# A change to a kernel

A Trainium2 kernel in Tile for eight cores. Each change is traced through the code before it is run; then its result is given, and at the end why.

## The inputs

From the reference program:

~~~python
D_MODEL = 1024
BATCH = 1
SEQ = 256
DEPTH = 2
DEC_BATCH = 1
DEC_SEQ = 256
PAST_LEN = 128
BRANCH_WIDTH = 512
N_BRANCHES = 5
DIFF_HEADS = 4
DIFF_HEAD_DIM = 64
DIFF_V_DIM = 128
PARTIAL_ROPE_DIM = DIFF_HEAD_DIM // 4
ROPE_THETA = 500000.0
SC_KERNEL = 3
CONF_KERNEL = 31
MLA_HEADS = 4
MLA_NOPE = 64
MLA_ROPE = 32
MLA_V = 128
MLA_Q_RANK = 256
MLA_KV_RANK = 128
MLA_ROPE_THETA = 10000.0
MEM_HEADS = 4
MEM_HEAD_DIM = 128
N_MEM = 256
Q_BLOCK = 128
EPS = 1e-6
IN_SPLITS = (
    DIFF_HEADS * 2 * DIFF_HEAD_DIM, DIFF_HEADS * 2 * DIFF_HEAD_DIM, DIFF_HEADS * DIFF_V_DIM, BRANCH_WIDTH,
    BRANCH_WIDTH, BRANCH_WIDTH, BRANCH_WIDTH, BRANCH_WIDTH,
    2 * BRANCH_WIDTH, BRANCH_WIDTH,
    MLA_Q_RANK, MLA_KV_RANK, MLA_ROPE, BRANCH_WIDTH,
    MEM_HEADS * MEM_HEAD_DIM, BRANCH_WIDTH,
    N_BRANCHES * D_MODEL,
)
IN_COLS = sum(IN_SPLITS)
kernel_name = "hybrid_parallel_gated_encoder"
_drawn_inputs = setup_float32
def setup_float32(seed: int = 0) -> dict:
    key = jax.random.key(0)
    ks = jax.random.split(key, 32)
    f32 = jnp.float32
    n = lambda k, shape, s=1.0: (jax.random.normal(k, shape, f32) * s)
    gain = lambda k, shape: 1.0 + 0.02 * jax.random.normal(k, shape, f32)
    return {
        "x_prompt": n(ks[0], (BATCH, SEQ, D_MODEL)),
        "x_sample": n(ks[1], (DEC_BATCH, DEC_SEQ, D_MODEL)),
        "mem_prompt": n(ks[2], (BATCH, N_MEM, D_MODEL)),
        "mem_sample": n(ks[3], (DEC_BATCH, N_MEM, D_MODEL)),
        "norm_pre": gain(ks[4], (DEPTH, D_MODEL)),
        "w_in": n(ks[5], (DEPTH, D_MODEL, IN_COLS), D_MODEL ** -0.5),
        "diff_lambda": n(ks[6], (DEPTH, 4, DIFF_HEAD_DIM), 0.1),
        "diff_subln": gain(ks[7], (DEPTH, DIFF_V_DIM)),
        "sconv_w": n(ks[8], (DEPTH, SC_KERNEL, BRANCH_WIDTH), SC_KERNEL ** -0.5),
        "conf_dw_w": n(ks[9], (DEPTH, CONF_KERNEL, BRANCH_WIDTH), CONF_KERNEL ** -0.5),
        "conf_dw_b": n(ks[10], (DEPTH, BRANCH_WIDTH), 0.02),
        "conf_ln_g": gain(ks[11], (DEPTH, BRANCH_WIDTH)),
        "conf_ln_b": n(ks[12], (DEPTH, BRANCH_WIDTH), 0.02),
        "mla_q_norm": gain(ks[13], (DEPTH, MLA_Q_RANK)),
        "mla_w_uq": n(ks[14], (DEPTH, MLA_Q_RANK, MLA_HEADS * (MLA_NOPE + MLA_ROPE)), MLA_Q_RANK ** -0.5),
        "mla_kv_norm": gain(ks[15], (DEPTH, MLA_KV_RANK)),
        "mla_w_ukv": n(ks[16], (DEPTH, MLA_KV_RANK, MLA_HEADS * (MLA_NOPE + MLA_V)), MLA_KV_RANK ** -0.5),
        "mem_norm": gain(ks[17], (DEPTH, D_MODEL)),
        "mem_w_kv": n(ks[18], (DEPTH, D_MODEL, 2 * MEM_HEADS * MEM_HEAD_DIM), D_MODEL ** -0.5),
        "w_branch": n(ks[19], (DEPTH, N_BRANCHES, BRANCH_WIDTH, D_MODEL), BRANCH_WIDTH ** -0.5),
        "w_out": n(ks[20], (DEPTH, D_MODEL, D_MODEL), D_MODEL ** -0.5),
        "norm_post": gain(ks[21], (DEPTH, D_MODEL)),
    }
def setup_float32(seed=0):
    import zlib
    import numpy as np
    out = dict(_drawn_inputs(seed))
    spreads = {}
    factors = {'diff_subln': 11.534,
     'conf_dw_b': 2.847,
     'conf_ln_g': 14.619,
     'conf_ln_b': 30.85,
     'mla_q_norm': 8.0,
     'mla_kv_norm': 8.0,
     'mem_norm': 8.0}
    for name, (base, spread) in spreads.items():
        noise = np.random.default_rng([zlib.crc32(name.encode()), seed]).standard_normal(out[name].shape)
        drawn = base * np.exp(spread * noise) if base else spread * noise
        out[name] = __import__('jax').numpy.asarray(drawn.astype(out[name].dtype))
    for name, factor in factors.items():
        out[name] = (out[name] * factor).astype(out[name].dtype)
    return out
def setup_inputs():
    return {k: jnp.asarray(v).astype(jnp.bfloat16) for k, v in setup_float32(0).items()}
~~~

## The kernel

This version passes the check below. Parts that the changes do not touch are left out, as marked.

~~~python
import math
from contextlib import ExitStack
import numpy as np
import concourse.bass as bass
from concourse import mybir
from concourse.kernels.custom_comms.operand import DstId, remote_transfer
from concourse.kernels.custom_comms.subchip_allgather import plan
from concourse.libnrt import PhysicalAddress, get_dma_mask_from_physical, logical_to_physical_core_id
BF = mybir.dt.bfloat16
HF = mybir.dt.float16
F32 = mybir.dt.float32
AF = mybir.ActivationFunctionType
ALU = mybir.AluOpType
AX = mybir.AxisListType
P = 128
T = 256
D = 1024
EPS = 1e-6
GROUP = [list(range(8))]
(A_Q, A_K, A_V, A_Z, B_B, B_C, B_X, B_Z, C_A, C_B, C_Z, D_CQ, D_CKV, D_KR, D_Z, E_Q, E_Z, GATES) = (
    0, 512, 1024, 1536, 2048, 2560, 3072, 3584, 4096, 4608, 5120, 5632, 5888, 6016, 6048, 6560, 7072, 7584)
def input_shard_spec():
    return {}
def _rope_consts():
    pos = np.arange(T, dtype=np.float32)
    def tab(rd, theta):
        inv = np.float32(theta) ** (-(np.arange(0, rd, 2, dtype=np.float32) / rd))
        ang = pos[:, None] * inv[None, :]
        return np.cos(ang).T, np.sin(ang).T
    def fill(cm, sm, r, base, rd, theta):
        c, s = tab(rd, theta)
        h = rd // 2
        for d in range(h):
            cm[base + d] = c[d]
            cm[base + h + d] = c[d]
            sm[base + d] = s[d]
            sm[base + h + d] = s[d]
            r[base + d, base + h + d] = -1.0
            r[base + h + d, base + d] = 1.0
# ... lines 40 to 44 left out
    eye = np.eye(P, dtype=np.float32)
    gsum = (np.arange(P)[:, None] % 32 == np.arange(P)[None, :] % 32).astype(np.float32) / D
    return (np.concatenate([eye, gsum], axis=1).astype(np.float16),
            np.concatenate([rd_.T, rm.T, cd, sd, cm, sm], axis=1).astype(np.float16))
def kernel(tc, ins, outs):
    with ExitStack() as es:
        kernel = _Kernel(tc, ins, outs, es)
        with tc.manual_schedule():
            kernel.run()
class _Kernel:
    DOUBLE = ("ga", "gb", "bc", "bx")
    def __init__(self, tc, ins, outs, es):
        self.tc, self.ins, self.outs, self.nc = tc, ins, outs, tc.nc
# ... lines 58 to 63 left out
        self.wk = es.enter_context(tc.sbuf_pool(name="wk", bufs=2))
# ... lines 65 to 73 left out
    def load_x(self, pre):
        x = self.cst.tile([P, 2, 2, T], BF, name=f"own_{pre}")
        for t in range(2):
            for j, n in enumerate(("prompt", "sample")):
                src = self.ins[f"{pre}_{n}"][0].rearrange("(t r i) c -> t r i c", t=2, r=4)[t][bass.ds(self.q, 1)]
                self.nc.sync.dma_start(out=x[:, j, t, :], in_=src.rearrange("o i (g c) -> (o g) i c", g=4))
        return x
    def mine(self, x):
        return x[:, bass.ds(self.st, 1), :, :].rearrange("p a t c -> p (a t) c")
    def load_gain(self):
        self.rows = self.cst.tile([64, 2, P], BF, name="rows")
        self.nc.sync.dma_start(out=self.rows[0:8], in_=self.ins["norm_pre"].rearrange("l (k c) -> k l c", c=P))
    def load_first(self):
        ins, rows = self.ins, self.rows
        qs = bass.ds(self.q * P, P)
        for out, src in ((rows[8:39], ins["conf_dw_w"].rearrange("l k c -> k l c")[:, :, qs]),
                         (rows[39:42], ins["sconv_w"].rearrange("l k c -> k l c")[:, :, qs]),
                         (rows[42:44], ins["mla_q_norm"].rearrange("l (k c) -> k l c", c=P)),
                         (rows[44:45], ins["mla_kv_norm"].rearrange("l (o c) -> o l c", o=1))):
            self.nc.sync.dma_start(out=out, in_=src)
    def small_loads(self):
        ins, cst = self.ins, self.cst
        qs = bass.ds(self.q * P, P)
        one = lambda ap: ap.rearrange("l (o c) -> o l c", o=1)
        self.rowz = cst.tile([4, 2, P], BF, name="rowz")
        self.gp = cst.tile([P, 2, T], BF, name="gp")
        self.dl = cst.tile([P, 2, 4 * 64], BF, name="dl")
# ... lines 101 to 110 left out
        for g in range(4):
            todo.append((self.gp[32 * g:32 * g + 32], ins["norm_post"][:, g * T:(g + 1) * T].partition_broadcast(32)))
        for out, src in todo:
            yield self.nc.sync.dma_start(out=out, in_=src)
    def hold(self, ap):
        n = self.nheld = getattr(self, "nheld", -1) + 1
        if n == 0:
            self.token = self.cst.tile([1, 128], BF, name="token")
        self.nc.sync.dma_start(out=self.token[0:1, n:n + 1], in_=ap if ap.dtype == BF else ap.bitcast(BF))
    def prep_gain(self, li):
        nc = self.nc
        ps = self.pt.tile([P, 8, P], BF, name="tr")
        nc.tensor.transpose(ps[:, 0, 0:8], self.rows[0:8, li, :], self.identb[0:8, 0:8])
        g = self.cst.tile([P, 8], F32, name=f"gn{li}")
        nc.vector.tensor_copy(g[:], ps[:, 0, 0:8])
        self.S[li]["gn"] = g
    def wload(self, li, key, src, shape, cols):
        t = self.w1.tile(shape, BF, name=f"w{key}", bufs=2 if key in self.DOUBLE else 1)
        self.W[li][key] = t
        self.paced(t, src.rearrange("(k p) c -> p k c", p=P)[:, :, cols])
    def paced(self, t, src):
        if t.shape[1] < 4 and t.shape[2] < T:
            self.nc.sync.dma_start(out=t[:], in_=src)
            return
        big = t.shape[1] == 8 or not self.skipped
        self.skipped = not big
        if big and len(self.flight) >= 3:
            self.hold(self.flight[-3][0:1, 0, 0:1])
        self.nc.sync.dma_start(out=t[:], in_=src)
        self.flight.append(t)
        next(self.smalls, None)
    def load_win(self, li, *names):
        cols = dict(ga=C_A, gb=C_B, bc=B_C, bx=B_X, aq=A_Q, ak=A_K, av=A_V, bb=B_B, bz=B_Z, eq=E_Q, cz=C_Z, az=A_Z, dz=D_Z, ez=E_Z)
        for n in names:
            self.wload(li, n, self.ins["w_in"][li], [P, 8, P], bass.ds(self.q * P + cols[n], P))
    def load_latent(self, li):
        self.wload(li, "cq", self.ins["w_in"][li], [P, 8, 416], slice(D_CQ, D_CQ + 416))
    def load_heads(self, li):
        self.wload(li, "uq", self.ins["mla_w_uq"][li], [P, 2, 96], bass.ds(self.q * 96, 96))
        self.wload(li, "ukv", self.ins["mla_w_ukv"][li], [P, 1, 192], bass.ds(self.q * 192, 192))
    def load_mem_w(self, li):
        for key, c in (("mk", 0), ("mv", 512)):
            self.wload(li, key, self.ins["mem_w_kv"][li], [P, 8, P], bass.ds(self.q * P + c, P))
    def load_gates(self, li, *which):
        for i in which:
            self.wload(li, f"g{i}", self.ins["w_in"][li], [P, 8, T], bass.ds(self.q * T + GATES + i * D, T))
    def load_late(self, li):
        self.load_gates(li, 4, 1, 0, 3, 2)
        for i in (1, 0, 3, 2, 4):
            self.wload(li, f"b{i}", self.ins["w_branch"][li][i], [P, 4, T], bass.ds(self.q * T, T))
        t = self.w1.tile([P, 2, D], BF, name="wo")
        self.W[li]["o"] = t
        self.paced(t, self.ins["w_out"][li][bass.ds(self.q * T, T), :].rearrange("(m p) c -> p m c", p=P))
    def rsqrt(self, out, ss, scale):
        nc, (n, m) = self.nc, out.shape
        v = self.sm.tile([P, m], F32, name=f"rv{m}")
        if scale == 1.0:
            nc.vector.tensor_scalar(out=v[0:n], in0=ss, scalar1=EPS, scalar2=None, op0=ALU.add)
        else:
            nc.vector.tensor_scalar(out=v[0:n], in0=ss, scalar1=scale, scalar2=EPS, op0=ALU.mult, op1=ALU.add)
        nc.gpsimd.tensor_tensor(out=out, in0=v[0:n], in1=self.mhalf[0:n, 0:m], op=ALU.pow)
    def row_ss(self, xs, scale):
        nc, n = self.nc, len(xs)
        ss = self.sm.tile([P, n], F32, name=f"rowss{n}")
        for t, x in enumerate(xs):
            jk = self.wk.tile([P, T], BF, name="rowjk", tag="junk")
            if t == 1:
                nc.vector.scalar_tensor_tensor(out=jk[:], in0=x, scalar=scale * scale, in1=x, op0=ALU.mult, op1=ALU.mult,
                                               accum_out=ss[:, t:t + 1])
                continue
            nc.scalar.activation(out=jk[:], in_=x, func=AF.Square, scale=scale, accum_out=ss[:, t:t + 1])
        return ss
    def row_r(self, ss):
        nc, n = self.nc, ss.shape[1]
        st = self.pt.tile([P, 512], F32, name="st", tag="tr")
        nc.tensor.matmul(st[:, 0:n], lhsT=self.gsum[:], rhs=ss[:], start=True, stop=True)
        r = self.sm.tile([P, n], F32, name=f"rowr{n}", bufs=3)
        self.rsqrt(r[:], st[:, 0:n], 1.0)
        return r
    def row_rms(self, xs, scale):
        return self.row_r(self.row_ss(xs, scale))
    def rows_hb(self, x, r):
        hb = self.wk.tile([P, T], HF, name="hb")
        self.nc.vector.tensor_scalar(out=hb[:], in0=x, scalar1=r, scalar2=None, op0=ALU.mult)
        return hb
    def rows_T(self, hb, pairs):
        nc = self.nc
        ps = self.pt.tile([P, 8, P], HF, name="tr")
        for j in range(2):
            nc.tensor.transpose(ps[:, j, :], hb[:, j * P:(j + 1) * P], self.ident)
        for dst, gain in pairs:
            nc.vector.tensor_tensor(out=dst.rearrange("p (g j) i -> p j g i", j=2),
                                    in0=ps[:, 0:2, :].rearrange("p j (g i) -> p j g i", g=4),
                                    in1=gain.rearrange("p (g j) -> p j g", j=2).unsqueeze(3).to_broadcast([P, 2, 4, 32]), op=ALU.mult)
    def prep_first(self, li):
        nc, cst, sl = self.nc, self.cst, self.S[li]
        ps = self.pt.tile([P, 8, P], BF, name="tr")
        nc.tensor.transpose(ps[:, 0, 0:45], self.rows[0:45, li, :], self.identb[0:45, 0:45])
        cv = cst.tile([P, 45], F32, name=f"cv{li}")
        nc.vector.tensor_copy(cv[:], ps[:, 0, 0:45])
        cvd = cst.tile([P, 34], BF, name=f"cvd{li}")
        nc.vector.tensor_scalar_mul(cvd[:, 0:31], cv[:, 8:39], 0.5)
        nc.vector.tensor_copy(cvd[:, 31:34], cv[:, 39:42])
        cvf = cst.tile([P, 34], F32, name=f"cvf{li}")
        nc.vector.tensor_copy(cvf[:], cvd[:])
        sl.update(gl=cv[:, 42:45], dg=cst.tile([P, 34, P], BF, name="dg", bufs=1), cvd=cvd, cvf=cvf)
    def prep_small(self, li):
        nc, cst, sl = self.nc, self.cst, self.S[li]
        ps = self.pt.tile([P, 8, P], BF, name="tr")
        nc.tensor.transpose(ps[:, 0, 0:4], self.rowz[:, li, :], self.identb[0:4, 0:4])
        lam0 = 0.8 - 0.6 * math.exp(-0.3 * li)
        dv = cst.tile([P, 4], F32, name=f"dv{li}")
        nc.vector.tensor_scalar_mul(dv[:, 0:1], ps[:, 0, 3:4], (1.0 - lam0) * 0.5)
        nc.vector.tensor_scalar_mul(dv[:, 1:3], ps[:, 0, 1:3], 0.5)
        nc.vector.tensor_copy(dv[:, 3:4], ps[:, 0, 0:1])
        sl.update(dv=dv)
    def prep_post(self):
        for li in range(2):
            gph = self.cst.tile([P, T], BF, name=f"gph{li}")
            self.nc.vector.tensor_scalar_mul(gph[:], self.gp[:, li, :], 0.5)
            self.S[li]["gph"] = gph
    def diag_act(self, li, a, b):
        sl = self.S[li]
        for j in range(a, b):
            self.nc.scalar.activation(out=sl["dg"][:, j, :], in_=self.identb, func=AF.Copy, scale=sl["cvf"][:, j:j + 1])
    def diag(self, li, a, b, eng=None):
        sl = self.S[li]
        (eng or self.nc.gpsimd).tensor_tensor(out=sl["dg"][:, a:b, :], in0=self.identb.unsqueeze(1).to_broadcast([P, b - a, P]),
                                              in1=sl["cvd"][:, a:b].unsqueeze(2).to_broadcast([P, b - a, P]), op=ALU.mult)
    def prep_lam(self, li):
        nc, sm, sl = self.nc, self.sm, self.S[li]
        lam0 = 0.8 - 0.6 * math.exp(-0.3 * li)
        dl = self.dl[:, li, :].rearrange("p (a b) -> p a b", a=4)
        j = sm.tile([P, 64], F32, name="dlj")
        acc = sm.tile([P, 2], F32, name="dla")
        for a in range(2):
            nc.vector.scalar_tensor_tensor(out=j[:], in0=dl[:, 2 * a], scalar=1.0, in1=dl[:, 2 * a + 1],
                                           op0=ALU.mult, op1=ALU.mult, accum_out=acc[:, a:a + 1])
        ex = sm.tile([P, 2], F32, name="dle")
        nc.scalar.activation(out=ex[:], in_=acc[:], func=AF.Exp)
        lam = self.cst.tile([P, 1], F32, name=f"lam{li}")
        nc.vector.tensor_sub(lam[:], ex[:, 0:1], ex[:, 1:2])
        nc.vector.tensor_scalar_add(lam[:], lam[:], lam0)
        sl["lam"] = lam
    def proj(self, w, rhs, o):
        for k in range(8):
            self.nc.tensor.matmul(o, lhsT=w[:, k, :], rhs=rhs(k), start=(k == 0), stop=(k == 7))
    def projT(self, w, rhs):
        ps = self.pp.tile([P, 512], F32, name="pj")
        o = ps[:, 0:T]
        self.proj(w, rhs, o)
        return o
    def tokmajor(self, lhs, rhs_of_k, nk, name):
        nc = self.nc
        ps = self.pp.tile([P, 512], F32, name="pj")
        for t in range(2):
            for k in range(nk):
                nc.tensor.matmul(ps[:, t * P:(t + 1) * P], lhsT=lhs(k, t), rhs=rhs_of_k(k), start=(k == 0), stop=(k == nk - 1))
        v = self.wk.tile([P, 2, P], HF, name=name, bufs=1)
        nc.scalar.copy(out=v[:].rearrange("p a b -> p (a b)"), in_=ps[:, 0:2 * P])
        return v
    def rope_mm(self, raw, n, rot):
        rp = self.pa.tile([P, 2, T], F32, name="at")
        self.nc.tensor.matmul(rp[0:n].rearrange("p a b -> p (a b)"), lhsT=rot[0:n, 0:n],
                              rhs=raw[0:n].rearrange("p a b -> p (a b)"), start=True, stop=True)
        return rp
    def rope_dve(self, raw, rp, n, cos, sin):
        nc = self.nc
        o = self.wk.tile([P, 2, T], HF, name="qk", bufs=1)
        t1 = self.wk.tile([P, 2, T], HF, name="qkt", bufs=1)
        bc = lambda tab: tab[0:n].unsqueeze(1).to_broadcast([n, 2, T])
        nc.vector.tensor_tensor(out=o[0:n], in0=raw[0:n], in1=bc(cos), op=ALU.mult)
        nc.vector.tensor_tensor(out=t1[0:n], in0=rp[0:n], in1=bc(sin), op=ALU.mult)
        nc.vector.tensor_tensor(out=o[0:n], in0=o[0:n], in1=t1[0:n], op=ALU.add)
        return o
    def recip(self, ssum):
        r = self.sm.tile([P, 2], F32, name="rs", bufs=4)
        self.nc.vector.reciprocal(r[:], ssum[:])
        return r
    def normed(self, p, r):
        pn = self.wk.tile([P, 2, T], HF, name="pn")
        for t in range(2):
            self.nc.vector.tensor_scalar(out=pn[:, t, :], in0=p[:, t, :], scalar1=r[:, t:t + 1], scalar2=None, op0=ALU.mult)
        return pn
    def scores(self, qT, kT, scale):
        nc = self.nc
        sp = self.pa.tile([P, 2, T], F32, name="at")
        for t in range(2):
            nc.tensor.matmul(sp[:, t, :], lhsT=qT[:, t * P:(t + 1) * P], rhs=kT, start=True, stop=True)
        m = self.sm.tile([P, 2], F32, name="m")
        nc.vector.reduce_max(m[:], sp[:], axis=AX.X)
        nm = self.sm.tile([P, 2], F32, name="nm")
        nc.vector.tensor_scalar_mul(nm[:], m[:], -scale)
        p = self.wk.tile([P, 2, T], HF, name="p", bufs=3)
        ssum = self.sm.tile([P, 2], F32, name="ssum", bufs=4)
        for t in range(2):
            nc.scalar.activation(out=p[:, t, :], in_=sp[:, t, :], func=AF.Exp, bias=nm[:, t:t + 1], scale=scale,
                                 accum_out=ssum[:, t:t + 1])
        return p, ssum
    def transp(self, a):
        nc = self.nc
        ps = self.pt.tile([P, 8, P], HF, name="tr")
        for t in range(2):
            for kt in range(2):
                nc.tensor.transpose(ps[:, kt * 2 + t, :], a[:, t, kt * P:(kt + 1) * P], self.ident)
        o = self.wk.tile([P, 2, T], HF, name="aT")
        nc.scalar.copy(out=o[:].rearrange("p a b -> p (a b)"), in_=ps[:, 0:4, :].rearrange("p a b -> p (a b)"))
        return o
    def silu2(self, li, name, hT):
        return self.silu2_tail(name, self.projT(self.W[li][name], hT))
    def silu2_tail(self, name, ps):
        nc = self.nc
        th = self.wk.tile([P, T], BF, name="th")
        nc.scalar.activation(out=th[:], in_=ps, func=AF.Tanh, scale=0.5)
        o = self.wk.tile([P, T], BF, name=f"s2{name}", bufs=1)
        nc.vector.scalar_tensor_tensor(out=o[:], in0=th[:], scalar=1.0, in1=ps, op0=ALU.add, op1=ALU.mult)
        return o
    def to(self, phys):
        pa = PhysicalAddress.from_phys(phys)
        return [DstId(rid=pa.rid, pnc=pa.pnc)]
    def sent(self, src):
        self.unread.append(src)
        return self.done
    def settle(self):
        if self.unread:
            self.cc.wait_inc(self.done, 16 * len(self.unread), acquire_for_writing=self.unread, block_collective=True)
        self.unread = []
    def send4(self, cc, slot, dst, src, sem):
        done = self.sent(src)
        for arm in self.tc.SwitchCoreId([mybir.EngineType.Pool], n=128):
            me = plan(4, arm.node_id_4 & 1)[arm.pa.phys]
            cc.remote_dma_fused([remote_transfer(dst_ids=self.to(w.dst), dma_engine_mask=w.engines, remote_sem=sem.sem,
                                                 src=src, dst=slot(me.rank)) for w in me.writes], local_sem=done)
        cc.wait_inc(sem, 16, acquire=[dst], expected_ns=2200)
    def scatter4(self, cc, dst, src, sem):
        for arm in self.tc.SwitchCoreId([mybir.EngineType.Pool], n=128):
# ... lines 347 to 349 left out
            for w in me.writes:
                rd = pl[w.dst].rank
                engines = [e for e in range(16) if w.engines >> e & 1]
                for g in range(4):
                    transfers.append(remote_transfer(
                        dst_ids=self.to(w.dst), dma_engine_mask=1 << engines[g], remote_sem=sem.sem,
                        src=src[32 * rd:32 * rd + 32, g * T:(g + 1) * T], dst=dst[32 * g:32 * g + 32, me.rank, :]))
            cc.remote_dma_fused(transfers)
        cc.wait_inc(sem, 16, acquire=[dst], expected_ns=2200)
    def send_rank0(self, cc, dst, src, sem):
        for arm in self.tc.SwitchCoreId([mybir.EngineType.Pool], n=128):
            r8 = arm.logical % 8
            p0 = logical_to_physical_core_id(arm.logical - r8, arm.node_id_4 & 1, trn_type="TRN2")
            mask = get_dma_mask_from_physical(arm.pa.phys, p0)
            engines = [e for e in range(16) if mask >> e & 1][:8]
            st, r = r8 // 4, r8 % 4
            cc.remote_dma_fused([remote_transfer(
                dst_ids=self.to(p0), dma_engine_mask=(1 << engines[2 * g]) | (1 << engines[2 * g + 1]), remote_sem=sem.sem,
                src=src[32 * g:32 * g + 32, :], dst=dst[32 * r:32 * r + 32, st, g * T:(g + 1) * T]) for g in range(4)])
            if r8 == 0:
                cc.wait_inc(sem, 64, acquire=[dst], expected_ns=2200)
    def run(self):
        nc, tc, cst, ev = self.nc, self.tc, self.cst, self.ev
        c1, c2 = _rope_consts()
        self.evf = [ev.tile([P, 2, D], BF, name=f"evf{t}") for t in range(2)]
        self.mhalf = cst.tile([P, 8], F32, name="mhalf")
        nc.vector.memset(self.mhalf[:], -0.5)
        self.ones = cst.tile([P, 1], BF, name="ones")
# ... lines 378 to 380 left out
        idn = cst.tile([P, 2 * P], HF, name="idn")
        nc.scalar.dma_start(out=idn[:], in_=nc.inline_tensor(c1, name="kident")[:])
        self.ident = idn[:, 0:P]
        warm = cst.tile([P, 1], F32, name="warm")
# ... lines 385 to 388 left out
        table = cst.tile([P, 2 * P + 4 * T], HF, name="table")
# ... lines 390 to 396 left out
        self.mrows = cst.tile([8, 2, P], BF, name="mrows")
        self.nc.sync.dma_start(out=self.mrows[:], in_=self.ins["mem_norm"].rearrange("l (k c) -> k l c", c=P))
        idb = cst.tile([P, P], BF, name="identb")
        nc.vector.tensor_copy(idb[:], self.ident)
        self.identb = idb[:]
        self.gsum = cst.tile([P, P], F32, name="gsum")
        nc.vector.tensor_copy(self.gsum[:], idn[:, P:2 * P])
        self.evh = ev.tile([P, 8, 8, 32], HF, name="evh")
        self.evm = [ev.tile([P, 8, 8, 32], HF, name=f"evm{li}") for li in range(2)]
        self.evc = ev.tile([P, 4, 4, 2, 32], HF, name="evlat")
        self.evs = ev.tile([P, 4, 4], F32, name="evs")
        self.evx = [ev.tile([P, 4, T], BF, name=f"ev{n}") for n in "abcde"]
        self.evz = [ev.tile([P, 4, T], BF, name=f"evz{t}") for t in range(2)]
        shared = [e[:] for e in [self.evh, *self.evm, self.evc, self.evs, *self.evx, *self.evz, *self.evf]]
        with tc.collective(replica_groups=GROUP, shared_outs=shared, sems=28) as cc:
            self.cc, self.sem, self.unread = cc, iter(cc.sems), []
            self.done = next(self.sem)
            self.hs = cst.tile([P, 2, 8, 32], HF, name="hs")
# ... lines 415 to 417 left out
            self.prep_gain(0)
            r = self.row_r(ss)
            hb = [self.rows_hb(self.x[t], r[:, t:t + 1]) for t in range(2)]
            for t in range(2):
                self.rows_T(hb[t], [(self.hs[:, t], self.S[0]["gn"][:])])
            self.send_rows(self.evh, self.hs)
            self.hold(self.hs[0:1, 1, 7, 31:32])
            self.smalls = self.small_loads()
            self.load_win(0, "ga", "bc", "bx", "aq", "ak")
            self.ownm = self.load_x("mem")
            nc.sync.dma_start(out=table[:], in_=nc.inline_tensor(c2, name="ktable")[:])
            self.load_win(0, "av")
# ... lines 430 to 437 left out
        for t in range(2):
            for s in range(2):
                nc.sync.dma_start(out=self.outs[s][0, t * P:(t + 1) * P, :], in_=self.evf[t][:, s, :])
    def send_rows(self, dst, src):
        cc, sem, done = self.cc, next(self.sem), self.sent(src[:])
        for arm in self.tc.SwitchCoreId([mybir.EngineType.Pool], n=128):
            me = plan(4, arm.node_id_4 & 1)[arm.pa.phys]
            transfers = []
            for w in me.writes:
                engines = [e for e in range(16) if w.engines >> e & 1]
                for t in range(2):
                    transfers.append(remote_transfer(
                        dst_ids=self.to(w.dst), dma_engine_mask=(1 << engines[2 * t]) | (1 << engines[2 * t + 1]), remote_sem=sem.sem,
                        src=src[:, t].rearrange("p k i -> p (k i)"), dst=dst[:, 4 * t + me.rank].rearrange("p k i -> p (k i)")))
            cc.remote_dma_fused(transfers, local_sem=done)
        cc.wait_inc(sem, 16, acquire=[dst[:]], expected_ns=2600)
    def H(self, t=None):
        a, b = (0, 8) if t is None else (4 * t, 4 * t + 4)
        return lambda k: self.evh[:, a:b, k, :]
    def contiguous(self, src, name):
        c = self.wk.tile([P, 8, 2, P], HF, name=name, bufs=1)
        for t in range(2):
            self.nc.vector.tensor_copy(c[:, :, t, :].rearrange("p k (r i) -> p k r i", r=4),
                                       src[:, 4 * t:4 * t + 4].rearrange("p r k i -> p k r i"))
        return c
    def mem_ss(self):
        x = self.mine(self.ownm)
        ss = self.sm.tile([P, 2], F32, name="memss")
        jk = self.wk.tile([P, T], BF, name="rowjk", tag="junk")
        for t in range(2):
            self.nc.scalar.activation(out=jk[:], in_=x[:, t, :], func=AF.Square, accum_out=ss[:, t:t + 1])
        return x, ss
    def mem_gain(self):
        nc, gm = self.nc, []
        for li in range(2):
            ps = self.pt.tile([P, 8, P], BF, name="tr")
            nc.tensor.transpose(ps[:, 0, 0:8], self.mrows[:, li, :], self.identb[0:8, 0:8])
            gm.append(self.cst.tile([P, 8], F32, name=f"gm{li}"))
            nc.vector.tensor_copy(gm[li][:], ps[:, 0, 0:8])
        return gm
    def mem_b(self, x, gm, r):
        self.ms = [self.wk.tile([P, 2, 8, 32], HF, name=f"ms{li}", bufs=1) for li in range(2)]
        hb = [self.rows_hb(x[:, t, :], r[:, t:t + 1]) for t in range(2)]
        for t in range(2):
            self.rows_T(hb[t], [(self.ms[li][:, t], gm[li][:]) for li in range(2)])
        self.send_rows(self.evm[0], self.ms[0])
    def mem_k(self, li):
        mc = self.contiguous(self.evm[li], "tokc")
        kep = self.projT(self.W[li]["mk"], lambda k: self.evm[li][:, :, k, :])
        ke = self.wk.tile([P, T], HF, name="ke", bufs=1)
        self.nc.scalar.copy(out=ke[:], in_=kep)
        return mc, ke
    def mem_v(self, li, mc):
        return self.tokmajor(lambda k, t: mc[:, k, t, :], lambda k: self.W[li]["mv"][:, k, :], 8, "ve")
    def mem_kv(self, li):
        mc, ke = self.mem_k(li)
        return ke, self.mem_v(li, mc)
    def latent_mm(self, li, ps, t, a=0, b=8):
        for k in range(a, b):
            self.nc.tensor.matmul(ps[32 * t:32 * t + 32, 0:416], lhsT=self.hs[:, t, k, :], rhs=self.W[li]["cq"][:, k, :],
                                  start=(k == 0), stop=(k == 7))
    def latent_a(self, li, ps):
        nc, wk, sm, gl = self.nc, self.wk, self.sm, self.S[li]["gl"]
        jk = wk.tile([P, 384], BF, name="jk", tag="junk")
        ss = sm.tile([P, 2], F32, name="ss2")
# ... lines 503 to 505 left out
        r = sm.tile([P, 2], F32, name="r2")
        self.rsqrt(r[0:64], ss[0:64], 1.0)
        c = wk.tile([P, 416], HF, name="cn", bufs=1)
        nc.scalar.copy(out=c[0:64, 384:416], in_=ps[0:64, 384:416])
        nc.vector.tensor_scalar(out=c[0:64, 0:256], in0=ps[0:64, 0:256], scalar1=r[0:64, 0:1], scalar2=None, op0=ALU.mult)
        nc.vector.tensor_scalar(out=c[0:64, 256:384], in0=ps[0:64, 256:384], scalar1=r[0:64, 1:2], scalar2=None, op0=ALU.mult)
        return c
    def latent_b(self, li, c):
        nc, wk, gl = self.nc, self.wk, self.S[li]["gl"]
        tp = self.pt.tile([P, 8, P], HF, name="tr")
# ... lines 516 to 518 left out
        cs = wk.tile([P, 4, 64], HF, name="cs", bufs=1)
# ... lines 520 to 525 left out
    def lat(self, s, n=P):
        return self.evc[0:n, :, s, :, :].rearrange("p r t i -> p t r i")
    def out_rows(self, li, t, yb):
        nc, w = self.nc, self.W[li]
        zb = self.wk.tile([P, D], BF, name="zb", bufs=1)
        for h in range(2):
            zp = self.pp.tile([P, 512], F32, name="pj")
            for m in range(2):
                nc.tensor.matmul(zp[:], lhsT=yb[:, m * P:(m + 1) * P], rhs=w["o"][:, m, h * 512:(h + 1) * 512],
                                 start=(m == 0), stop=(m == 1))
            (nc.scalar.copy if h == 0 else nc.vector.tensor_copy)(out=zb[:, h * 512:(h + 1) * 512], in_=zp[:])
        return zb
    def post_a1(self, li, t):
        sp = self.pa.tile([P, 512], F32, name="sp", tag="at")
        for r in range(4):
            self.nc.tensor.matmul(sp[:, 0:T], lhsT=self.identb, rhs=self.evz[t][:, r, :], start=(r == 0), stop=(r == 3))
        ss = self.row_ss([sp[:, 0:T]], 0.5)
        sg = self.wk.tile([P, T], F32, name="sg", tag="yt")
        self.nc.vector.tensor_tensor(out=sg[:], in0=sp[:, 0:T], in1=self.S[li]["gph"][:], op=ALU.mult)
        self.sg = sg, ss
    def post_a2(self, li, t):
        nc, wk = self.nc, self.wk
        sg, ss = self.sg
        rz = self.row_r(ss)
        if li == 1:
            o = wk.tile([P, T], BF, name="fin")
        else:
            o = self.cst.tile([P, T], F32, name=f"x1_{t}")
        nc.vector.scalar_tensor_tensor(out=o[:], in0=sg[:], scalar=rz[:], in1=self.x[t], op0=ALU.mult, op1=ALU.add)
        if li == 1:
            self.send_rank0(self.cc, self.evf[t][:], o, next(self.sem))
        self.x[t] = o[:]
    def post_ss(self, t):
        self.ssn = self.row_ss([self.x[t]], 1.0)
    def post_a3(self):
        self.rnext = self.row_r(self.ssn)
    def post_b(self, t):
        self.rows_T(self.rows_hb(self.x[t], self.rnext[:]), [(self.hs[:, t], self.S[1]["gn"][:])])
        view = self.evh[:].rearrange("p a k i -> p a (k i)")
        self.send4(self.cc, lambda r: view[:, 4 * t + r, :], self.evh[:, 4 * t:4 * t + 4],
                   self.hs[:, t].rearrange("p k i -> p (k i)"), next(self.sem))
    def layer(self, li):
        nc, tc, wk, sm, cc = self.nc, self.tc, self.wk, self.sm, self.cc
        w, sl = self.W[li], self.S[li]
        evs, evx = self.evs, self.evx
        H = self.H()
        v32 = lambda ap: ap.rearrange("p (t r i) -> p t r i", t=2, r=4)
        names = (("gb", "ga"), ("bc", "bx"), ("aq", "ak"))
        pairs = [None] * 3
        def pair(n, t=None, js=(0, 1)):
            if pairs[n] is None:
                pairs[n] = self.pp.tile([P, 2, T], F32, name="pr", tag="pj")
            for j in js:
                o = pairs[n][:, j, :] if t is None else pairs[n][:, j, t * P:(t + 1) * P]
                self.proj(w[names[n][j]], self.H(t), o)
        hc = wk.tile([P, 8, 2, P], HF, name="tokc", bufs=1)
        def hcopy(t):
            nc.vector.tensor_copy(hc[:, :, t, :].rearrange("p k (r i) -> p k r i", r=4),
                                  self.evh[:, 4 * t:4 * t + 4].rearrange("p r k i -> p k r i"))
        def va_mm(ps, t):
            for k in range(8):
                nc.tensor.matmul(ps[:, t * P:(t + 1) * P], lhsT=hc[:, k, t, :], rhs=w["av"][:, k, :], start=(k == 0), stop=(k == 7))
        def va_out(ps):
            va = wk.tile([P, 2, P], HF, name="va", bufs=1)
            nc.scalar.copy(out=va[:].rearrange("p a b -> p (a b)"), in_=ps[:, 0:T])
            return va
        cin = wk.tile([P, T + 30], HF, name="cin", bufs=1)
        bin_ = wk.tile([P, T + 2], BF, name="bin", bufs=1)
        raw = wk.tile([P, 2, T], HF, name="raw")
        def pair_c():
            gb, ga = pairs[0][:, 0, :], pairs[0][:, 1, :]
            th = wk.tile([P, T], BF, name="th")
            nc.scalar.activation(out=th[:], in_=gb, func=AF.Tanh, scale=0.5)
            nc.vector.scalar_tensor_tensor(out=cin[:, 15:15 + T], in0=th[:], scalar=1.0, in1=ga, op0=ALU.add, op1=ALU.mult)
        def pair_b():
            bcs = wk.tile([P, T], BF, name="bcs", bufs=1)
            nc.scalar.copy(out=bcs[:], in_=pairs[1][:, 0, :])
            nc.vector.tensor_tensor(out=bin_[:, 1:1 + T], in0=bcs[:], in1=pairs[1][:, 1, :], op=ALU.mult)
        def pads():
            nc.vector.memset(cin[:, 0:15], 0.0)
            nc.vector.memset(cin[:, T + 15:T + 30], 0.0)
            nc.vector.memset(bin_[:, 0:1], 0.0)
            nc.vector.memset(bin_[:, T + 1:T + 2], 0.0)
        order = ((1, 0), (3, 2), (4,))
        tg, ysum = {}, {}
        def gates(t, group, pool=None):
            ps = (pool or self.pp).tile([P, 512], F32, name="gt", tag="at" if pool else "pj")
# ... lines 613 to 619 left out
            g = wk.tile([P, n], BF, name=f"tg{group}")
            nc.scalar.activation(out=g[:], in_=ps[:, 0:n], func=AF.Tanh, scale=0.5)
            if group == 0:
                nc.vector.tensor_scalar(out=g[:], in0=g[:], scalar1=1.0, scalar2=None, op0=ALU.add)
            tg[t, group] = g
        def branch(t, group):
            ps = self.pp.tile([P, 512], F32, name="pj")
# ... lines 627 to 633 left out
            if group == 0:
                bs = wk.tile([P, 2 * T], BF, name="bs", bufs=1)
                nc.scalar.copy(out=bs[:], in_=ps[:])
                pr = wk.tile([P, 2 * T], BF, name="prod", bufs=1)
                nc.gpsimd.tensor_tensor(out=pr[:], in0=bs[:], in1=g[:], op=ALU.mult)
                ysum[t] = wk.tile([P, T], F32, name="ysum")
                nc.gpsimd.tensor_tensor(out=ysum[t][:], in0=pr[:, 0:T], in1=pr[:, T:2 * T], op=ALU.add)
            elif group == 1:
                yt = wk.tile([P, 2 * T], F32, name="yt2", bufs=1)
                nc.vector.scalar_tensor_tensor(out=yt[:], in0=g[:], scalar=1.0, in1=ps[:], op0=ALU.add, op1=ALU.mult)
                ysum[t, 1] = wk.tile([P, T], F32, name="ysum1", bufs=1)
                nc.vector.tensor_tensor(out=ysum[t, 1][:], in0=yt[:, 0:T], in1=yt[:, T:2 * T], op=ALU.add)
                nc.vector.tensor_tensor(out=ysum[t][:], in0=ysum[t][:], in1=ysum[t, 1][:], op=ALU.add)
            else:
                yt = wk.tile([P, T], F32, name="yt")
                nc.vector.scalar_tensor_tensor(out=yt[:], in0=g[:], scalar=1.0, in1=ps[:, 0:T], op0=ALU.add, op1=ALU.mult)
                yb = wk.tile([P, T], BF, name="yb")
                nc.vector.tensor_tensor(out=yb[:], in0=ysum[t][:], in1=yt[:], op=ALU.add)
                return yb
        def conv(js, start=False, stop=False):
            for j in js:
                nc.tensor.matmul(ups[:, 0:T], lhsT=sl["dg"][:, j, :], rhs=cin[:, j:j + T], start=start and j == js[0],
                                 stop=stop and j == js[-1])
        lps = self.po.tile([P, 512], F32, name="po")
        if li == 0:
            hsc = wk.tile([P, 8, 2, 32], HF, name="hsc", bufs=1)
            for t in range(2):
                nc.scalar.copy(out=hsc[:, :, t, :], in_=self.hs[:, t])
            for k in range(8):
                nc.tensor.matmul(lps[0:64, 0:416], lhsT=hsc[:, k].rearrange("p t i -> p (t i)"), rhs=w["cq"][:, k, :],
                                 start=(k == 0), stop=(k == 7))
            self.prep_first(0)
            self.diag(0, 0, 8)
            self.diag(0, 15, 23, nc.vector)
            self.diag(0, 23, 31, nc.vector)
            lat = self.latent_a(li, lps)
            self.diag(0, 8, 15)
            pads()
            pair(0)
            pair_c()
            pair(1, js=(0,))
            self.latent_b(li, lat)
            self.diag(0, 31, 34)
            ups = self.po.tile([P, 512], F32, name="po")
            conv(range(15, 31), start=True)
            pair(1, js=(1,))
            pair(2)
            nc.scalar.copy(out=raw[:], in_=pairs[2][:])
            pair_b()
            conv(range(5))
            rp = self.rope_mm(raw, P, self.rotd)
            qk = self.rope_dve(raw, rp, P, self.cosd, self.sind)
            hcopy(0)
            hcopy(1)
            memx, mss = self.mem_ss()
            conv(range(5, 15), stop=True)
        else:
            self.post_a1(0, 1)
            self.latent_mm(li, lps, 0, 0, 3)
            pads()
            self.post_a2(0, 1)
            self.latent_mm(li, lps, 0, 3, 8)
            self.post_ss(1)
            pair(0, 0)
            self.post_a3()
            pair(1, 0)
            self.post_b(1)
            self.hold(self.hs[0:1, 1, 7, 31:32])
            self.flight = []
            self.load_heads(1)
            self.load_win(1, "bz", "bb", "az", "dz", "eq", "ez", "cz")
            self.load_late(1)
            pair(2, 0)
            hcopy(0)
            vps = self.pa.tile([P, 512], F32, name="vps", tag="at")
            va_mm(vps, 0)
# ... lines 710 to 713 left out
            ups = self.po.tile([P, 512], F32, name="po")
            pair(1, 1)
            self.latent_b(li, lat)
            pair_b()
            pair(2, 1)
            nc.scalar.copy(out=raw[:], in_=pairs[2][:])
            hcopy(1)
            conv(range(8), start=True)
            va_mm(vps, 1)
            rp = self.rope_mm(raw, P, self.rotd)
            va = va_out(vps)
        if li == 1:
            qk = self.rope_dve(raw, rp, P, self.cosd, self.sind)
            conv(range(8, 31), stop=True)
        u = wk.tile([P, T], HF, name="u", bufs=1)
        u2 = wk.tile([P, T], BF, name="u2", bufs=1)
        pr = [self.scores(qk[c * 64:(c + 1) * 64, 0, :], qk[c * 64:(c + 1) * 64, 1, :], 0.125) for c in range(2)]
        if li == 0:
            vps = self.pp.tile([P, 512], F32, name="pj")
            va_mm(vps, 0)
            va_mm(vps, 1)
            va = va_out(vps)
            self.prep_small(0)
            self.prep_lam(0)
        dv, lam = sl["dv"], sl["lam"]
        nc.vector.tensor_scalar_add(u[:], ups[:, 0:T], dv[:, 3:4])
        nc.vector.tensor_tensor(out=u2[:], in0=u[:], in1=u[:], op=ALU.mult)
        bz = self.silu2(li, "bz", H)
        bb = self.projT(w["bb"], H)
        if li == 0:
            mem = memx, self.mem_gain(), self.row_r(mss)
        stp = self.pt.tile([P, 512], F32, name="stp", tag="tr")
        for t in range(2):
            nc.tensor.matmul(stp[:, t:t + 1], lhsT=u[:, t * P:(t + 1) * P], rhs=self.ones[:], start=True, stop=True)
            nc.tensor.matmul(stp[:, 2 + t:3 + t], lhsT=u2[:, t * P:(t + 1) * P], rhs=self.ones[:], start=True, stop=True)
        sb_ps = self.po.tile([P, 512], F32, name="po")
        for j in range(3):
            nc.tensor.matmul(sb_ps[:, 0:T], lhsT=sl["dg"][:, 31 + j, :], rhs=bin_[:, j:j + T], start=(j == 0), stop=(j == 2))
        stm = wk.tile([P, 4], F32, name="stm", bufs=1)
        nc.vector.tensor_copy(stm[:], stp[:, 0:4])
        if li == 1:
            self.settle()
        self.send4(cc, lambda r: evs[:, r, :], evs[:], stm[:], next(self.sem))
        bbz = wk.tile([P, T], BF, name="bbz", bufs=1)
        nc.vector.scalar_tensor_tensor(out=bbz[:], in0=bb, scalar=0.5, in1=bz[:], op0=ALU.mult, op1=ALU.mult)
        omb = wk.tile([P, T], BF, name="omb", bufs=1)
        nc.vector.tensor_tensor(out=omb[:], in0=bbz[:], in1=sb_ps[:, 0:T], op=ALU.mult)
        self.send4(cc, lambda r: evx[1][:, r, :], evx[1][:], omb[:], next(self.sem))
        qd = self.pp.tile([P, 512], F32, name="pj")
        for k in range(2):
            nc.tensor.matmul(v32(qd[0:96, 0:T]), lhsT=w["uq"][:, k, :], rhs=self.lat(k), start=(k == 0), stop=(k == 1))
        nc.tensor.matmul(v32(qd[0:64, T:2 * T]), lhsT=w["ukv"][:, 0, 0:64], rhs=self.lat(2), start=True, stop=True)
        rawd = wk.tile([P, 2, T], HF, name="raw")
        nc.vector.tensor_copy(v32(rawd[64:96, 1, :]), self.evc[64:96, :, 3, :, :].rearrange("p r t i -> p t r i"))
        ckv = wk.tile([P, T], HF, name="ckv", bufs=1)
        nc.vector.tensor_copy(v32(ckv[:]), self.lat(2))
        nc.scalar.copy(out=rawd[0:96, 0, :], in_=qd[0:96, 0:T])
        nc.scalar.copy(out=rawd[0:64, 1, :], in_=qd[0:64, T:2 * T])
        az_ps = self.projT(w["az"], H)
        if li == 0:
            self.mem_b(*mem)
        if li == 0:
            self.prep_first(1)
            self.diag(1, 0, 16)
        az = self.silu2_tail("az", az_ps)
        rs = [self.recip(s) for p, s in pr]
        lr = sm.tile([P, 2], F32, name="lr")
        nc.vector.tensor_scalar(out=lr[:], in0=rs[1][:], scalar1=lam[:], scalar2=None, op0=ALU.mult)
        acomb = wk.tile([P, 2, T], HF, name="acomb", bufs=1)
        for t in range(2):
            tmp = wk.tile([P, T], HF, name="atmp")
            nc.vector.tensor_scalar(out=tmp[:], in0=pr[1][0][:, t, :], scalar1=lr[:, t:t + 1], scalar2=None, op0=ALU.mult)
            nc.vector.scalar_tensor_tensor(out=acomb[:, t, :], in0=pr[0][0][:, t, :], scalar=rs[0][:, t:t + 1],
                                           in1=tmp[:], op0=ALU.mult, op1=ALU.subtract)
        rp = self.rope_mm(rawd, 96, self.rotm)
        qkd = self.rope_dve(rawd, rp, 96, self.cosm, self.sinm)
        vd = self.tokmajor(lambda k, t: ckv[:, t * P:(t + 1) * P], lambda k: w["ukv"][:, 0, 64:192], 1, "vd")
        dz_ps = self.projT(w["dz"], H)
        if li == 0:
# ... lines 793 to 796 left out
        eq = wk.tile([P, T], HF, name="eq", bufs=1)
# ... lines 798 to 802 left out
        oa = self.po.tile([P, 512], F32, name="po")
# ... lines 804 to 807 left out
        ssa = sm.tile([P, 2], F32, name="ssa")
        jka = wk.tile([P, T], BF, name="jka", tag="junk")
# ... lines 810 to 812 left out
        sts = wk.tile([P, 4], F32, name="sts", bufs=1)
        nc.vector.tensor_reduce(out=sts[:], in_=evs[:].rearrange("p r f -> p f r"), axis=AX.X, op=ALU.add)
        mv = wk.tile([P, 4], F32, name="mvv", bufs=1)
        nc.vector.tensor_scalar_mul(mv[:], sts[:], 1.0 / 512)
        var = wk.tile([P, 2], F32, name="var", bufs=1)
        nc.vector.tensor_tensor(out=var[:], in0=mv[:, 0:2], in1=mv[:, 0:2], op=ALU.mult)
        nc.vector.tensor_sub(var[:], mv[:, 2:4], var[:])
        cols = wk.tile([P, 4], F32, name="cols", bufs=1)
# ... lines 821 to 826 left out
        chi = wk.tile([P, 4], BF, name="chi", bufs=1)
        nc.vector.tensor_copy(chi[:], cols[:])
        clo = wk.tile([P, 4], BF, name="clo", bufs=1)
        nc.vector.tensor_sub(clo[:], cols[:], chi[:])
        pnd = self.normed(pd, rd)
        ra = sm.tile([P, 2], F32, name="ra")
        self.rsqrt(ra[:], ssa[:], 1.0 / 128)
        on = wk.tile([P, T], HF, name="on", bufs=1)
        for t in range(2):
            nc.vector.tensor_scalar(out=on[:, t * P:(t + 1) * P], in0=oa[:, t * P:(t + 1) * P], scalar1=ra[:, t:t + 1],
                                    scalar2=None, op0=ALU.mult)
        cz_ps = self.projT(w["cz"], H)
        gates(0, 2)
        bcp = self.pa.tile([P, 4, P], F32, name="at")
# ... lines 841 to 845 left out
        otp = self.pt.tile([P, 8, P], HF, name="tr")
        for t in range(2):
            nc.tensor.transpose(otp[:, t, :], on[:, t * P:(t + 1) * P], self.ident)
        un = wk.tile([P, T], F32, name="un", bufs=1)
# ... lines 850 to 852 left out
        thc = wk.tile([P, T], BF, name="thc", bufs=1)
        nc.scalar.activation(out=thc[:], in_=un[:], func=AF.Tanh, scale=dv[:, 1:2], bias=dv[:, 2:3])
        oma = wk.tile([P, T], BF, name="oma", bufs=1)
# ... lines 856 to 858 left out
        def values(pT, v, z, i):
            ps = self.po.tile([P, 512], F32, name="po")
            for kt in range(2):
                nc.tensor.matmul(ps[:, 0:T], lhsT=v[:, kt, :], rhs=pT[:, kt, :], start=(kt == 0), stop=(kt == 1))
            om = wk.tile([P, T], BF, name=f"om{i}", bufs=1)
            nc.vector.scalar_tensor_tensor(out=om[:], in0=ps[:, 0:T], scalar=0.5, in1=z[:], op0=ALU.mult, op1=ALU.mult)
            return om
# ... lines 866 to 869 left out
        nc.vector.tensor_scalar(out=un[:], in0=un[:], scalar1=dv[:, 1:2], scalar2=dv[:, 2:3], op0=ALU.mult, op1=ALU.add)
        uc = wk.tile([P, T], BF, name="uc", bufs=1)
        nc.vector.scalar_tensor_tensor(out=uc[:], in0=thc[:], scalar=1.0, in1=un[:], op0=ALU.add, op1=ALU.mult)
        omc = wk.tile([P, T], BF, name="omc", bufs=1)
        nc.vector.scalar_tensor_tensor(out=omc[:], in0=uc[:], scalar=0.5, in1=cz[:], op0=ALU.mult, op1=ALU.mult)
        self.send4(cc, lambda r: evx[2][:, r, :], evx[2][:], omc[:], next(self.sem))
        gates(0, 0)
        pTe = self.transp(pne)
        gates(0, 1)
        ome = values(pTe, ve, ez, 4)
        self.send4(cc, lambda r: evx[4][:, r, :], evx[4][:], ome[:], next(self.sem))
        if li == 0:
            self.prep_gain(1)
            self.prep_small(1)
            self.prep_lam(1)
            self.prep_post()
            self.send_rows(self.evm[1], self.ms[1])
            self.hold(ome[0:1, T - 1:T])
            self.load_latent(1)
            self.load_mem_w(1)
            self.load_win(1, "gb", "ga")
            self.diag(1, 16, 25, nc.vector)
        branch(0, 0)
        def hold_for(ap, *loads):
            if li == 0:
                self.hold(ap)
                self.flight = []
                for f, *a in loads:
                    f(1, *a)
        branch(0, 1)
        gates(1, 0)
        yb = branch(0, 2)
        gates(1, 1)
# ... lines 903 to 930 left out
~~~

## The check

Each version is built for the chip and then run in the instruction-level simulator with its race detector on. The run must end, and the outputs must be finite and agree with the reference within bounds. A version can fail by a data race, a semaphore race, a deadlock, NaN or inf, wrong values, a read of memory that it has not written, or a refusal by the build. The simulator fills memory that was never written with NaN and refuses most reads of bytes that still belong to an earlier tile. Tile gives a tile its slot at its first write; tiles of one tag take their slots in the order in which the code first writes them, while other ready work may be reordered; a deadlock over slots is found when the kernel is built.

## Change 1, to the kernel above

~~~diff
--- before.py
+++ after.py
@@ -475,12 +475,17 @@
             gm.append(self.cst.tile([P, 8], F32, name=f"gm{li}"))
             nc.vector.tensor_copy(gm[li][:], ps[:, 0, 0:8])
         return gm
-    def mem_b(self, x, gm, r):
-        self.ms = [self.wk.tile([P, 2, 8, 32], HF, name=f"ms{li}", bufs=1) for li in range(2)]
-        hb = [self.rows_hb(x[:, t, :], r[:, t:t + 1]) for t in range(2)]
-        for t in range(2):
-            self.rows_T(hb[t], [(self.ms[li][:, t], gm[li][:]) for li in range(2)])
-        self.send_rows(self.evm[0], self.ms[0])
+    def mem_hb(self, x, r):
+        self.hbm = []
+        for t in range(2):
+            hb = self.wk.tile([P, T], HF, name=f"hbm{t}", bufs=1)
+            self.nc.vector.tensor_scalar(out=hb[:], in0=x[:, t, :], scalar1=r[:, t:t + 1], scalar2=None, op0=ALU.mult)
+            self.hbm.append(hb)
+    def mem_b(self, li, gm):
+        ms = self.wk.tile([P, 2, 8, 32], HF, name="ms", bufs=1)
+        for t in range(2):
+            self.rows_T(self.hbm[t], [(ms[:, t], gm[:])])
+        self.send_rows(self.evm[li], ms)
     def mem_k(self, li):
         mc = self.contiguous(self.evm[li], "tokc")
         kep = self.projT(self.W[li]["mk"], lambda k: self.evm[li][:, :, k, :])
@@ -663,6 +668,7 @@
                 nc.tensor.matmul(lps[0:64, 0:416], lhsT=hsc[:, k].rearrange("p t i -> p (t i)"), rhs=w["cq"][:, k, :],
                                  start=(k == 0), stop=(k == 7))
             self.prep_first(0)
+            gm = self.mem_gain()
             self.diag(0, 0, 8)
             self.diag(0, 15, 23, nc.vector)
             self.diag(0, 23, 31, nc.vector)
@@ -683,10 +689,9 @@
             conv(range(5))
             rp = self.rope_mm(raw, P, self.rotd)
             qk = self.rope_dve(raw, rp, P, self.cosd, self.sind)
-            hcopy(0)
-            hcopy(1)
             memx, mss = self.mem_ss()
             conv(range(5, 15), stop=True)
+            memr = self.row_r(mss)
         else:
             self.post_a1(0, 1)
             self.latent_mm(li, lps, 0, 0, 3)
@@ -729,19 +734,23 @@
         u2 = wk.tile([P, T], BF, name="u2", bufs=1)
         pr = [self.scores(qk[c * 64:(c + 1) * 64, 0, :], qk[c * 64:(c + 1) * 64, 1, :], 0.125) for c in range(2)]
         if li == 0:
+            hcopy(0)
+            hcopy(1)
+            self.mem_hb(memx, memr)
             vps = self.pp.tile([P, 512], F32, name="pj")
             va_mm(vps, 0)
             va_mm(vps, 1)
             va = va_out(vps)
             self.prep_small(0)
             self.prep_lam(0)
+            self.prep_first(1)
         dv, lam = sl["dv"], sl["lam"]
         nc.vector.tensor_scalar_add(u[:], ups[:, 0:T], dv[:, 3:4])
         nc.vector.tensor_tensor(out=u2[:], in0=u[:], in1=u[:], op=ALU.mult)
         bz = self.silu2(li, "bz", H)
         bb = self.projT(w["bb"], H)
         if li == 0:
-            mem = memx, self.mem_gain(), self.row_r(mss)
+            self.mem_b(0, gm[0])
         stp = self.pt.tile([P, 512], F32, name="stp", tag="tr")
         for t in range(2):
             nc.tensor.matmul(stp[:, t:t + 1], lhsT=u[:, t * P:(t + 1) * P], rhs=self.ones[:], start=True, stop=True)
@@ -771,9 +780,6 @@
         nc.scalar.copy(out=rawd[0:64, 1, :], in_=qd[0:64, T:2 * T])
         az_ps = self.projT(w["az"], H)
         if li == 0:
-            self.mem_b(*mem)
-        if li == 0:
-            self.prep_first(1)
             self.diag(1, 0, 16)
         az = self.silu2_tail("az", az_ps)
         rs = [self.recip(s) for p, s in pr]
@@ -883,7 +889,7 @@
             self.prep_small(1)
             self.prep_lam(1)
             self.prep_post()
-            self.send_rows(self.evm[1], self.ms[1])
+            self.mem_b(1, gm[1])
             self.hold(ome[0:1, T - 1:T])
             self.load_latent(1)
             self.load_mem_w(1)
~~~

### Trace

1. The diff, hunk by hunk.
 - `mem_b` is split. `mem_hb` writes two new `wk` tiles, `hbm0` and `hbm1` ([128, 256] fp16, `bufs=1`). The new `mem_b(li, gm)` takes one tile `ms` ([128, 2, 8, 32] fp16, `bufs=1`) on each call, where `ms0` and `ms1` had separate tags.
 - `mem_gain()` moves up behind `prep_first(0)` (PSUM tag `tr`, tiles `gm0`, `gm1`).
 - `hcopy(0)`, `hcopy(1)` leave the place before `mem_ss`; `memr = self.row_r(mss)` comes in after the conv.
 - After `scores` stand the two `hcopy` calls, `mem_hb` and, later, `prep_first(1)`.
 - `self.mem_b(0, gm[0])` follows `bb`, before `stp`.
 - The old `mem_b` and `prep_first(1)` after `az_ps` go; `diag(1, 0, 16)` stays.
 - `send_rows(self.evm[1], self.ms[1])` becomes `self.mem_b(1, gm[1])`.

2. Space in SBUF. `ms0` plus `ms1` was 2 × 1024 = 2048 bytes per partition. `ms` plus `hbm0` plus `hbm1` is 1024 + 512 + 512 = 2048. The sum is unchanged, and `hb` keeps its tag for other callers.

3. Names and producers. Is `gm` written before use? `mem_gain` transposes `self.mrows[:, li, :]`, loaded in `run`, and copies eight columns into `gm0` and `gm1`. The list is bound in the li = 0 arm, and both uses are under `if li == 0`. `rows_T` receives `gm[:]` of [128, 8], which rearranges to [128, 2, 4]. `memr` is bound in the same arm and read by `mem_hb` as `r[:, t:t + 1]`; the tag `rowr2` has three slots. Legal for VectorE: fp32 scalar, bf16 in, fp16 out, all in SBUF. Values match the former ones.

4. Does the earlier `prep_first(1)` disturb layer 0's `dg`? It calls `cst.tile([P, 34, P], BF, name="dg", bufs=1)`, but a slot is taken at the first write, which is `self.diag(1, 0, 16)`, still after the `sb_ps` matmuls read `sl["dg"][:, 31 + j, :]`. `sl` is `self.S[0]`, and the update goes to `self.S[1]`. `cv1`, `cvd1`, `cvf1` have names of their own, and `rows[0:45]` holds both layers from `load_first`. No overwrite there.

5. The moved `hcopy`. `hc` carries tag `tokc` with one slot. Its first writes now follow `scores` and still precede `va_mm(vps, 0)`. The later `contiguous(..., "tokc")` in `mem_k` comes after `va_mm`, so first-write order is kept.

6. PSUM tag `tr`. The new order is `prep_first(0)`, two tiles of `mem_gain`, `latent_b`, `memr`'s `st`, `prep_small(0)`, `prep_first(1)`, two of `rows_T`, then `stp`. Each is read by a VectorE or ScalarE instruction printed next to its write, apart from lines left out in `latent_b`. None is kept across another's first write, so the slots turn over.

7. Semaphores of the sends. `send_rows` takes `next(self.sem)`, and all cores run the same order, so drawing evm[0]'s semaphore before that of `stm` moves the assignment identically everywhere. The total is unchanged. The arrival count stays at 16.

8. Now the single `ms`. Question: what must finish before the second `ms` may take the slot?
 First trip, li = 0: `rows_T` writes `ms[:, 0]`, `ms[:, 1]`; `send_rows` runs `done = self.sent(src[:])`, which does `self.unread.append(src)`, and the fused remote DMA gets `local_sem=done`. The list holds an access pattern of the first `ms` tile.
 The arrival wait is `cc.wait_inc(sem, 16, acquire=[dst[:]], expected_ns=2600)`: it acquires the destination `evm[0]`, not the source. The source is handed back only by `settle`: `self.cc.wait_inc(self.done, 16 * len(self.unread), acquire_for_writing=self.unread, block_collective=True)`.

9. Where does `settle` run between the two `mem_b` calls? After the first come the sends of `stm`, `omb`, later `omc` and `ome`. The printed call is `if li == 1: self.settle()`, skipped in layer 0. Some layer 0 lines are left out, and they are not guessed at; layer 1 copies into `stm` before its printed `settle`, so an earlier one is expected, but the printed lines show none before `self.mem_b(1, gm[1])`.
 On the printed list at that point: `hs`, `ms` (first), `stm`, `omb`, `omc`, `ome`. All of these had separate slots, and formerly `ms1` did as well. That explains the two tags in the passing code: each source stays occupied until one common `settle`.

10. Second trip, li = 1: `self.wk.tile(..., name="ms", bufs=1)` makes a new tile of the same tag. Its first write is VectorE's `tensor_tensor` in `rows_T(self.hbm[0], ...)`. With one slot, it needs the first `ms` tile to be released, and a release depends on all accessors of that tile.
 One accessor is the later `settle`, since the first tile's access pattern is still in `self.unread` and is passed as `acquire_for_writing`.
 That `settle` also counts the second send. After `send_rows(self.evm[1], ms)` the list holds both `ms` entries, and with the printed six plus one the wait asks for 16 × 7 = 112 on `done`. The seventh 16 comes only from the second send, which reads the second `ms`.
 So: second write waits for the slot; the slot waits for `settle`; `settle` waits for the second send; that send waits for the second write. The circle closes without regard to speed.

11. Could an unsettled source be released on its own? If the release ignored `settle`, the second write would meet the first send's read, with no printed wait on `done` between them. Does `evm[0]`'s arrival order it? That semaphore counts what peers wrote here, not when this core's source was read. The Trainium skill's DMA page states that only the full completion increment tells that a transfer has finished, and here the count for the send's source is on `done`. This branch would be a data race, so the suspicion stays open either way; step 10 is the reading that follows from tile release.

12. `hbm0` and `hbm1` live from `mem_hb` to the second `mem_b`. No other tile uses their tags, so both reads find the right bytes. `self.ms` has no other printed use.

13. Weighing. The gains, `dg`, `hc`, the space and the arrival semaphores hold. The fault is the one-slot `ms`, reused while its first tile is still on the `unread` list. The cycle through slot, `settle` and second send does not depend on schedule and would be met at build time, ahead of any race in the run. A data race is the second possibility, and a `settle` in an unprinted line the only way to a pass. The forecast is a deadlock over the slot of `ms`.

Verdict before the run: it deadlocks (chance of passing: 8 in 100).

### Result

The version deadlocked.

~~~text
concourse.bass_interp.DeadlockException: Deadlock detected!
Tile ms_2135 (needed by I-2139, InstTensorTensor from kernel.py::202) is waiting for a slot of tag 'ms' (without tag= or offset=, a tile's tag is its name) of pool 'wk' (bufs=1); all of that tag's slots are held by ms_837.
If the tiles on a line above must be live at the same time, raise bufs= for their tag or give some of them another tag.
Core 0, ins I-2143, InstTensorTensor from kernel.py::202 deadlocked waiting for instruction I-2139, InstTensorTensor from kernel.py::202 to start in instruction I-2143
Core 0, ins I-2144, BassTileSwitchBlock from kernel.py::443 deadlocked waiting for instruction I-2139, InstTensorTensor from kernel.py::202 to complete in instruction I-2144
Core 0, ins I-2144, BassTileSwitchBlock from kernel.py::443 deadlocked waiting for instruction I-2143, InstTensorTensor from kernel.py::202 to complete in instruction I-2144
Core 0, ins I-2273, InstRemoteWaitInc from kernel.py::453 deadlocked waiting for instruction I-2231, InstRemoteDMAHostgenTriggerAnt from kernel.py::452 to start in instruction I-2273
Core 0, ins I-2273, InstRemoteWaitInc from kernel.py::453 deadlocked waiting for instruction I-2206, InstRemoteDMAHostgenTriggerAnt from kernel.py::452 to start in instruction I-2273
~~~

## Trying a fix

Step 10 found it: `ms_2135`, first written by I-2139 in `rows_T`, needs the one `ms` slot held by `ms_837`. The repair must settle the first send's source before the second `mem_b` writes; settling there keeps the space total, which two tags would raise by 1024 bytes.

~~~diff
--- before.py
+++ after.py
@@ -890,4 +890,5 @@
             self.prep_lam(1)
             self.prep_post()
+            self.settle()
             self.mem_b(1, gm[1])
             self.hold(ome[0:1, T - 1:T])
~~~

The added `settle` waits only for sends already issued, so the first `ms` can be released before the second is written. Its `block_collective=True` keeps the second send's increment of `done` behind the wait, and the emptied `unread` makes the next count start afresh. SBUF and the semaphore count stay the same. The remaining risk is a second slot conflict among the moved tiles, or one in the left-out tail of layer 0. Chance of passing: 82 in 100.

The patched version passed the check.

The run confirms that settling before the second `mem_b` opens the ring; the patched version was not run on a chip. The patch cures the fault but orders more than needed: Pool also waits for the other unsettled sources, and later sends stand behind it, so that overlap is given up. "The repair must settle" is too strong: `name=f"ms{li}"` in `mem_b` would give each tile its own slot, for the 1024 bytes named.

## Why change 1 failed

The rule is that a one-slot tag gives its slot to the next tile only after every use of the earlier one, and a source on `self.unread` is in use until `settle`. The slot rule comes from the stated check and the message; the ring through `settle` comes from the code. Before the change, `ms0` and `ms1` had a slot each, so the second write waited for no release and one later `settle` could count both sends.

On a chip. The build stops while the instructions are being ordered, so no program exists and nothing reaches a chip.

The trace in hindsight. The forecast was right, and step 10 decided it; the part of the ring through `settle` rests on the code. Step 9 rested partly on left-out lines: whether a `settle` stands among the unprinted layer 0 lines was not known, and step 13 kept it as the only way to a pass. The result settles that none frees the first tile in time. The list of six sources, and the 112 of step 10, count printed sends only. Step 9 is also wrong that the common `settle` explains the two tags of the passing code: the old `mem_b` wrote `ms0` and `ms1` in one loop before either was sent, so they needed two slots in any case. Step 4 credits all of `rows[0:45]` to `load_first`, which loads only rows 8 to 44; rows 0 to 7 come from `load_gain`, and the conclusion there stands. Step 11's alternative, a data race if the release ignored `settle`, did not come about; in the patched version the second write comes after the wait for the first send's full count on `done`, which closes that way too.

To carry over. When a change gives two sent tiles one tag with `bufs=1`, check whether the wait that frees the first source also counts the second send; if it does, the second tile can never be written.
